# A change to a kernel

A Trainium2 kernel in raw Bass. Each change is traced through the code before it is run; then its result is given, and at the end why.

## The inputs

From the reference program:

~~~python
D_MODEL = 1024
BATCH = 1
SEQ = 512
DEPTH = 2
CHUNK = 64
QBLOCK = 128
HEAD_DIM = 64
EPS = 1e-6
H_FOX = 8
H_CHK = 8
N_LEFT_CHUNKS = 8
BAND = (N_LEFT_CHUNKS + 1) * CHUNK
REL_CLIP = 256
N_REL = CHUNK - 1 + REL_CLIP + 1
FORGET_BIAS = 3.0
H_SB = 8
H_MLA = 8
Q_LORA = 384
KV_LORA = 256
NOPE_DIM = 64
ROPE_DIM = 32
V_DIM = 64
ROPE_THETA = 10000.0
D_FF = 4 * D_MODEL
N_EVEN = (DEPTH + 1) // 2
N_ODD = DEPTH // 2
W_FOX = H_FOX * HEAD_DIM
W_CHK = H_CHK * HEAD_DIM
W_SB = H_SB * HEAD_DIM
W_MLA = H_MLA * V_DIM
SPLIT_AB = [W_FOX, W_FOX, W_FOX, H_FOX, W_CHK, W_CHK, W_CHK]
SPLIT_CD = [W_SB, W_SB, W_SB, Q_LORA, KV_LORA, ROPE_DIM]
IN_AB = sum(SPLIT_AB)
IN_CD = sum(SPLIT_CD)
MIX_AB = W_FOX + W_CHK
MIX_CD = W_SB + W_MLA
DEPTH_2 = 1
NORM_EPS = 1e-6
NEG_INF = -1e30
FORCE_SCORE = 1e9
DIFF_HEADS = 4
DIFF_VDIM = 2 * HEAD_DIM
DIFF_Q_BLOCK = 128
NSA_HEADS = 8
NSA_KV_GROUPS = 2
NSA_HPG = NSA_HEADS // NSA_KV_GROUPS
CMP_LEN = 32
CMP_STRIDE = 16
SEL_LEN = 64
WINDOW = 512
def setup_inputs(seed=0):
    out = dict(first_inputs(seed))
    for name, value in second_inputs(seed + 1).items():
        if name != "x":
            out[name + "_2"] = value
    return out
def setup_inputs(seed=0):
    import zlib
    import numpy as np
    out = dict(_drawn_inputs(seed))
    spreads = {}
    factors = {'rel_bias': 2.786,
     'q_norm': 8.0,
     'kv_norm': 5.384,
     'attn_norm_g_2': 4.949,
     'diff_subln_g_2': 7.46,
     'cmp_pe_k_2': 8.0,
     'cmp_pe_v_2': 3.51,
     'ffn_norm_g_2': 4.114,
     'final_norm_g_2': 2.808}
    for name, (base, spread) in spreads.items():
        noise = np.random.default_rng([zlib.crc32(name.encode()), seed]).standard_normal(out[name].shape)
        drawn = base * np.exp(spread * noise) if base else spread * noise
        out[name] = jnp.asarray(drawn.astype(out[name].dtype))
    for name, factor in factors.items():
        out[name] = (out[name] * factor).astype(out[name].dtype)
    return out
~~~

## The kernel

This version passes the check below. Parts that the changes do not touch are left out, as marked.

~~~python
from contextlib import ExitStack, contextmanager
import numpy as np
import concourse.bass as bass
from concourse import mybir
F32 = mybir.dt.float32
F32R = mybir.dt.float32r
I32 = mybir.dt.int32
ALU = mybir.AluOpType
ACT = mybir.ActivationFunctionType
X = mybir.AxisListType.X
P = 128
S = 512
# ... lines 13 to 15 left out
SLAB = 8 * P
HEAD = 64
# ... lines 18 to 30 left out
CQ = 2 * 32
# ... lines 32 to 42 left out
def columns(spec):
    at, out = 0, {}
    for name, width in spec:
        out[name] = slice(at, at + width)
# ... lines 47 to 98 left out
AB_AHEAD, AB_STEPS, HALF, TURN_AT = 30, 32, 3, 5
TABLES = {8: 0, 11: 1, 19: 2, 23: 3}
def units(items, low, high):
    at = 0
    for name, p, n in items:
        for j in range(n):
            if low <= at < high:
# ... lines 106 to 109 left out
def half(s, side):
    low = AB_AHEAD + (2 * s + side) * HALF
    return low, low + HALF
# ... lines 113 to 124 left out
def out_tile(n, kt):
    cuts = (0,) + OUT_CUTS[n] + (KT,)
    part = max(k for k in range(len(cuts)) if cuts[k] <= kt)
    name = "rest" if part == len(cuts) - 2 else "part%d" % part
    return name, n, kt - cuts[part], cuts[part + 1] - cuts[part]
# ... lines 130 to 132 left out
def is_late(name, p):
    return name[:4] in ("part", "rest") or (p >= 4 and name != "vt")
# ... lines 135 to 157 left out
E_GROUPS = [(6, (("q", 0), ("k", 0), ("v", 0), ("kc", 0))), (6, (("vc", 0), ("q", 1), ("k", 1), ("v", 1))),
            (8, (("mix", 0, (("q", 2), ("k", 2), ("v", 2))),)),
            (10, (("q", 3), ("mix", 1, (("k", 3), ("v", 3), ("ks", 0))))),
            (8, (("nq", 0), ("ng", 0), ("kw", 0), ("vs", 0), ("vw", 0))),
            (64, (("nq", 1), ("b", 0), ("b", 1), ("nq", 2), ("b", 2), ("b", 3), ("nq", 3),
# ... lines 163 to 167 left out
ROTATED = ("q", "k", "kc", "ks", "kw", "nq")
# ... lines 169 to 200 left out
E_ROPE = {}
for h in sorted(E_PLAN):
    for name, p, turn in ends_of(h):
        if name in ROTATED:
            E_ROPE[name, p] = len(E_ROPE) + 1
# ... lines 206 to 212 left out
FINAL = [(0, 1), (1, 2), (2, 4), (4, 6), (6, 7), (7, 8)]
def y_rows(y_out, n):
    low, high = FINAL[n]
    return y_out[low * P:high * P, :].rearrange("(j p) s -> p j s", p=P)
def build(nc, slabs, x_in, params_in, consts_in, pos1_in, pos2_in, rel_in, lam_in, y_out):
    n_slabs = slabs.shape[0]
    rel_rows = nc.dram_tensor("rel_rows", (8, E_LEN), F32, kind="Internal").ap()
    with ExitStack() as stack:
        def sb(name, shape, dt=F32, scope=stack):
            return scope.enter_context(nc.sbuf_tensor(name, [P] + list(shape), dt))
        def sem(name):
            return stack.enter_context(nc.semaphore(name))
        G = stack.enter_context(nc.psum_tensor("gemm_banks", [P, 3, S], F32))
        SC = stack.enter_context(nc.psum_tensor("score_banks", [P, 4, S], F32))
        OB = stack.enter_context(nc.psum_tensor("out_bank", [P, S], F32))
        x = sb("x", [KT, S])
        h_hi, h_lo = sb("h_hi", [KT, S], F32R), sb("h_lo", [KT, S], F32R)
# ... lines 230 to 236 stand in the diff
        q_t, k_t = sb("q_t", [2, S], F32, region), sb("k_t", [2, S], F32, region)
        region.close()
# ... lines 239 to 244 stand in the diff
        V, VT = sb("V", [2, NB, P]), sb("VT", [S])
        probs, turned = sb("probs", [2, 2, S]), sb("turned", [2, S])
        tmp = sb("tmp", [4, S])
        small = sb("small", [32])
        top, mass, share = sb("top", [2, 2]), sb("mass", [2, 2]), sb("share", [2, 2])
        wf = sb("wf", [KT, 40], F32R)
        tops, cmp_w, sub_g = sb("tops", [NB, 2]), sb("cmp_w", [NB, 2]), sb("sub_g", [1])
        neg_lam = sb("neg_lam", [1])
        rstd, rstd_in = sb("rstd", [S]), sb("rstd_in", [S])
        gain2 = sb("gain2", [KT])
        region = ExitStack()
        fox = sb("fox", [S], F32R, region)
        fox_of = sb("fox_of", [4, P], F32R, region)
        table, causal_ab = sb("table", [2, 2, S], F32, region), sb("causal_ab", [S], F32, region)
        lam_parts = sb("lam_parts", [S], F32, region)
        region.close()
        region = ExitStack()
        cn_hi, cn_lo = sb("cn_hi", [C_TILES, S], F32R, region), sb("cn_lo", [C_TILES, S], F32R, region)
        kr = sb("kr", [S], F32, region)
        inner = ExitStack()
        c_raw = sb("c_raw", [C_TILES, S], F32, inner)
# ... lines 266 to 272 stand in the diff
        gates = sb("gates", [NB, 24], F32, region)
        sc_c, pc = sb("sc_c", [NB, CQ], F32, region), sb("pc", [NB, CQ], F32, region)
        blk = sb("blk", [CMP_M, CC], F32, region)
        blk_hi, blk_lo = sb("blk_hi", [CMP_M, CC], F32R, region), sb("blk_lo", [CMP_M, CC], F32R, region)
        left = ExitStack()
        x2 = sb("x2", [2, S], F32, left)
        left.close()
        left = ExitStack()
        hs, hx, hidT = sb("hs", [256], F32, left), sb("hx", [2, CC], F32, left), sb("hidT", [2, CC], F32, left)
        left.close()
        region.close()
        region = ExitStack()
        m_first = sb("m_first", [KT, S], F32, region)
        g_b = sb("g_b", [KT, S], F32, region)
        del m_first
        region.close()
        region = ExitStack()
        m_hi, m_lo = sb("m_hi", [KT, S], F32R, region), sb("m_lo", [KT, S], F32R, region)
        region.close()
        hold = stack.enter_context(nc.sbuf_tensor("region_m", [P, 2 * KT * S + 4], F32))
        del hold
        region = ExitStack()
        sq, acc, acc2 = sb("sq", [2, S], F32, region), sb("acc", [S], F32, region), sb("acc2", [S], F32, region)
        region.close()
        region = ExitStack()
        soft = sb("soft", [2, 2, S], F32, region)
        region.close()
        region = ExitStack()
        sq_e, rs = sb("sq_e", [S], F32, region), sb("rs", [S], F32, region)
        pcT = sb("pcT", [2, S], F32, region)
        region.close()
        hold = stack.enter_context(nc.sbuf_tensor("region_n", [P, 4 * S], F32))
        del hold
# ... lines 306 to 318 left out
        swapped, rope_ready = sem("swapped"), sem("rope_ready")
# ... lines 320 to 334 left out
        scored, maxed, weighed = sem("scored"), sem("maxed"), sem("weighed")
# ... lines 336 to 338 left out
        block = stack.enter_context(nc.Block())
        marks = {}
        @block.sync
        def _(sp):
# ... lines 343 to 349 left out
            for cosine, pos_in in ((cos1, pos1_in), (cos2, pos2_in)):
# ... lines 351 to 358 left out
            for n in range(0, len(FINAL), 2):
                sp.wait_ge(y_ready, n + 1)
                sp.dma_start(y_rows(y_out, n), x[:, slice(*FINAL[n]), :]).then_inc(y_stored, 16)
            sp.wait_ge(y_stored, 16 * len(FINAL))
        @block.gpsimd
        def _(pool):
            with pool.Fori(0, n_slabs // 2) as i:
                for j in range(2):
                    for k in range(2):
                        part = slice(k * (SLAB // 2), (k + 1) * (SLAB // 2))
                        pool.wait_ge(slab_hi, i * 4 + (2 * j + k + 1))
                        pool.tensor_tensor(w_lo[:, j, part], raw[:, j, part], w_hi[:, j, part].bitcast(F32),
                                           ALU.subtract).then_inc(slab_split, 1)
            if n_slabs % 2:
                for k in range(2):
                    part = slice(k * (SLAB // 2), (k + 1) * (SLAB // 2))
                    pool.wait_ge(slab_hi, 2 * n_slabs + k - 1)
                    pool.tensor_tensor(w_lo[:, 0, part], raw[:, 0, part], w_hi[:, 0, part].bitcast(F32),
                                       ALU.subtract).then_inc(slab_split, 1)
        @block.tensor
        def _(pe):
# ... lines 380 to 384 left out
            def product(out, kt, width, rhs_hi, rhs_lo, first, last, col=None):
                col = kt * P if col is None else col
                w = slice(col, col + width)
                high, low = w_hi[:, c.slab.slot, w], w_lo[:, c.slab.slot, w]
                pe.matmul(out, high, rhs_hi, start=first, stop=False)
                pe.matmul(out, high, rhs_lo, start=False, stop=False)
                return pe.matmul(out, low, rhs_hi, start=False, stop=last)
# ... lines 392 to 405 left out
            def norm_sum(squares, sums=None, bank=1):
                c.acc.now += squares
                pe.wait_ge(acc_ready, c.acc.at())
                pe.matmul(OB[:, :] if bank else SC[:, 3, :], ones, (acc if sums is None else sums)[:, :], start=True,
                          stop=True).then_inc(norm_full, 1)
            pe.wait_ge(zeros_ready, 1)
            for n in range(5):
                pe.matmul(SC[:, 0, :], turned[:, 0, 0:P], turned[:, 0, :], start=True, stop=True)
# ... lines 414 to 423 left out
            for kt in range(KT):
                pe.matmul(OB[0:40, :], wf[:, kt, :], h_hi[:, kt, :], start=kt == 0, stop=False, skip_group_check=True)
                last = pe.matmul(OB[0:8, :], wf[:, kt, 0:8], h_lo[:, kt, :], start=False, stop=kt == KT - 1,
                                 skip_group_check=True)
# ... lines 428 to 447 left out
            def products(low, high):
                for name, p, j, n in units(AB_ITEMS, low, high):
# ... lines 450 to 466 left out
            def scores(s):
# ... lines 468 to 475 left out
                if p < 4:
                    for head in range(2):
                        rows = slice(HEAD * head, HEAD * (head + 1))
                        pe.matmul(SC[:, 2 * b + head, 0:w], fox_of[rows, p, :], fox[rows, 0:w],
                                  start=True, stop=False, skip_group_check=True)
                for head in range(2):
                    rows = slice(HEAD * head, HEAD * (head + 1))
                    pe.matmul(SC[:, 2 * b + head, 0:w], q_t[rows, p % 2, i * P:w], k_t[rows, p % 2, 0:w],
                              start=(p >= 4), stop=True, skip_group_check=True).then_inc(scored, 1)
# ... lines 485 to 492 left out
            def values(s):
# ... lines 494 to 499 left out
                for j in range(i + 1):
                    for head in range(2):
                        chans = slice(HEAD * head, HEAD * (head + 1))
                        last = pe.matmul(OB[chans, i * P:w], V[:, p % 2, j, chans],
                                         turned[:, head, j * P:(j + 1) * P], start=(j == 0), stop=(j == i),
                                         skip_group_check=True)
                        if j == i:
                            last.then_inc(valued, 1)
            def early_out(n, low, high):
# ... lines 509 to 511 left out
                for kt in range(low, high):
# ... lines 513 to 520 left out
                    last = pe.matmul(bank, low_w, u_hi[:, kt, :], start=False, stop=kt == KT - 1,
                                     skip_group_check=True)
# ... lines 523 to 591 left out
            def cd_products(tiles):
                for name, p, j, n in tiles:
# ... lines 594 to 599 left out
                    else:
                        bank = open_ring(at) if j == 0 else G[:, at, :]
                        if name[:4] in ("part", "rest"):
# ... lines 603 to 618 left out
            def cd_bias(s):
# ... lines 620 to 622 left out
                for head in range(2):
                    pe.matmul(SC[:, 2 * b + head, i * P:w], ident_r[:, :], strict_r[:, :], start=True, stop=False,
                              skip_group_check=True)
            def cd_scores(s):
                p, i, b, w = block_of(s)
                if p >= 4:
# ... lines 629 to 632 left out
                    for head in range(2):
                        q, k = ((QT, KTT), (QM, KM))[head]
                        pe.matmul(SC[:, 2 * b + head, 0:w], q[0:96, p % 2, i * P:w], k[0:96, p % 2, 0:w], start=True,
                                  stop=True, skip_group_check=True).then_inc(scored, 1)
# ... lines 637 to 639 left out
                for head in range(2):
                    rows = slice(HEAD * head, HEAD * (head + 1))
                    pe.matmul(SC[:, 2 * b + head, 0:w], q_t[rows, p % 2, i * P:w], k_t[rows, p % 2, 0:w], start=False,
                              stop=True, skip_group_check=True).then_inc(scored, 1)
            def cd_flip(s):
                p, i, b, w = block_of(s)
                pe.wait_ge(evened, cd_evened(s))
                for head in range(2):
                    for j in range(i + 1):
                        last = pe.transpose(SC[:, 2 * b + head, j * P:(j + 1) * P],
                                            probs[:, b, head, j * P:(j + 1) * P], ident)
                last.then_inc(flipped, 1)
            def cd_values(s):
# ... lines 653 to 658 left out
                for j in range(i + 1):
                    for head in range(2):
                        chans = slice(HEAD * head, HEAD * (head + 1))
                        last = pe.matmul(OB[chans, i * P:w], V[:, p % 2, j, chans],
                                         turned[:, head, j * P:(j + 1) * P], start=(j == 0), stop=(j == i),
                                         skip_group_check=True)
# ... lines 665 to 693 left out
            def e_tile(name, p, j, n):
# ... lines 695 to 700 left out
                if name == "w1":
                    if j == 0:
                        pe.wait_ge(blk_lo_ready, p + 1)
                    cols = slice(unit % 8 * P, unit % 8 * P + 256)
                    high, low = w_hi[:, c.slab.slot, cols], w_lo[:, c.slab.slot, cols]
                    pe.matmul(bank[0:CC, 0:256], blk_hi[:, j, :], high, start=(j == 0), stop=False)
                    pe.matmul(bank[0:CC, 0:256], blk_lo[:, j, :], high, start=False, stop=False)
                    last = pe.matmul(bank[0:CC, 0:256], blk_hi[:, j, :], low, start=False, stop=(j == n - 1))
# ... lines 709 to 725 left out
            def e_turn(name, p):
# ... lines 727 to 739 left out
                elif name == "w2":
                    pe.wait_ge(hid_ready, p + 1)
                    w2 = PC[("w2_k", "w2_v")[p]].start
                    for t in range(2):
                        cols = params[:, w2 + HEAD * t:w2 + HEAD * (t + 1)]
                        if p == 0:
                            last = pe.matmul(bank[0:HEAD, 0:CC], cols, hidT[:, t, :], start=(t == 0), stop=(t == 1))
                    for g in range(2 * p):
                        for t in range(2):
                            cols = params[:, w2 + HEAD * t:w2 + HEAD * (t + 1)]
                            last = pe.matmul(bank[0:CMP_BLOCKS, HEAD * g:HEAD * (g + 1)],
                                             hidT[:, t, CMP_BLOCKS * g:CMP_BLOCKS * (g + 1)], cols,
                                             start=(t == 0), stop=(t == 1))
                elif name == "ns":
                    pe.wait_ge(sub_sq, p + 1)
                    last = pe.matmul(bank, ones, sq_e[:, :], start=True, stop=True)
                elif name == "cs":
# ... lines 757 to 764 stand in the diff
                        last = pe.transpose(bank[0:CQ, i * P:(i + 1) * P], pc[:, i, :], ident)
                close_ring(last, at, name, p)
            def e_half(h):
                for name, p, j, n in E_PLAN.get(h, ()):
                    if n == 1:
                        e_turn(name, p)
                    else:
                        e_tile(name, p, j, n)
            def e_scores(s):
                p, i, br, w = e_step(s)
# ... lines 775 to 790 stand in the diff
                pe.wait_ge(evened, 112 + (s + 1 if s < DIFF_STEPS else 2 * (s + 1) - DIFF_STEPS))
                for head in range(1 if br == 0 else 2):
                    for j in range(i + 1):
                        last = pe.transpose(SC[:, 2 * b + head, j * P:(j + 1) * P],
                                            probs[:, b, head, j * P:(j + 1) * P], ident)
                last.then_inc(flipped, 1)
            def e_compressed(s):
                p, i, br, w = e_step(s)
                if br == 1:
                    if i == 0:
                        pe.wait_ge(gemm_free, max(done["pct", p], done["w2", 1]))
# ... lines 802 to 806 left out
                    pe.matmul(OB[:, i * P:w], V_cmp[:, :], pcT[:, p % 2, i * P:w], start=True, stop=False,
                              skip_group_check=True)
            def e_values(s):
                p, i, br, w = e_step(s)
                pe.wait_ge(taken, E_BASE + s + 1)
                if br == 0:
# ... lines 813 to 817 left out
                    for j in range(i + 1):
                        last = pe.matmul(OB[:, i * P:w], V[:, p % 2, j, :], turned[:, 0, j * P:(j + 1) * P],
                                         start=(j == 0), stop=(j == i), skip_group_check=True)
                    last.then_inc(valued, 1)
                    return
                if p == 0 and i == 0:
                    pe.wait_ge(gemm_free, done[("vst", "vwt")[br - 1], 0])
                for j in range(i + 1):
                    for head in range(2):
                        chans = slice(HEAD * head, HEAD * (head + 1))
                        last = pe.matmul(OB[chans, i * P:w], (V_sel, V_win)[br - 1][:, j, chans],
                                         turned[:, head, j * P:(j + 1) * P], start=False, stop=(br == 2 and j == i),
                                         skip_group_check=True)
# ... lines 831 to 879 left out
        def _(act):
            c = Counts()
            def split(off=2):
# ... lines 883 to 887 left out
                for k in range(2):
                    part = slice(k * (SLAB // 2), (k + 1) * (SLAB // 2))
                    act.activation(w_hi[:, m % 2, part], raw[:, m % 2, part], ACT.Copy).then_inc(slab_hi, 1)
# ... lines 891 to 894 left out
            def link(ins):
                ins.then_inc(act_step, 1)
                c.link.now += 1
                act.wait_ge(act_step, c.link.at())
# ... lines 899 to 934 left out
            def residual(j, gains, more=None):
# ... lines 936 to 938 left out
                if more is not None:
# ... lines 940 to 954 left out
            def products(low, high):
                for name, p, j, n in units(AB_ITEMS, low, high):
# ... lines 957 to 961 left out
            def weigh(s, w):
# ... lines 963 to 966 left out
                for head in range(2):
                    act.activation(probs[:, b, head, 0:w], SC[:, 2 * b + head, 0:w], ACT.Exp,
                                   bias=top[:, b, head:head + 1], scale=-1.0,
                                   accum_out=mass[:, b, head:head + 1]).then_inc(weighed, 1)
            def even(s, w, need):
                b = s % 2
                act.wait_ge(shared, need)
# ... lines 974 to 1097 left out
            def soften(s):
                if s < STICK_STEPS:
                    b, w = s % 2, (s % 4 + 1) * P
                    z, part = SC[:, 2 * b:2 * b + 2, 0:w], soft[:, b, :, 0:w]
                    act.wait_ge(scored, 2 * (AB_STEPS + s + 1))
# ... lines 1103 to 1110 left out
                if s < STICK_STEPS:
                    act.activation(c_raw[:, 0:2, 0:w], z, ACT.Relu)
                    act.activation(part, part, ACT.Ln, bias=ones[:, 0:1]).then_inc(softened, 1)
# ... lines 1114 to 1152 left out
            def windows(src, kv):
                for g in range(2):
                    rows = slice(64 * g, 64 * g + 64)
                    act.activation(x2[0:64, g, :], src[rows, :], ACT.Copy).then_inc(x2_ready, 1)
                    act.activation(x2[64:128, g, 0:S - 1], src[rows, 1:S], ACT.Copy).then_inc(x2_ready, 1)
# ... lines 1158 to 1160 left out
            def e_late(name, p):
                if name == "kc":
                    act.wait_ge(rope_ready, E_ROPE["kc", 0])
# ... lines 1164 to 1186 left out
            def e_swaps(h):
                for name, p, turn in ends_of(h):
                    if name in ROTATED:
                        n = E_ROPE[name, p]
                        act.wait_ge(gemm_free, taken_out[name, p])
                        if n > 2:
                            act.wait_ge(rope_ready, n - 2)
# ... lines 1194 to 1301 left out
            for n in range(len(FINAL)):
                if n % 2:
                    act.wait_ge(y_ready, n + 1)
                    act.dma_start(y_rows(y_out, n), x[:, slice(*FINAL[n]), :]).then_inc(y_stored, 16)
            act.wait_ge(y_stored, 16 * len(FINAL))
        @block.vector
        def _(dve):
            c = Counts()
            def link(ins):
                ins.then_inc(dve_step, 1)
                c.link.now += 1
                dve.wait_ge(dve_step, c.link.at())
# ... lines 1314 to 1318 left out
            def move(dst, rows=slice(0, P), cols=slice(0, S)):
                dve.tensor_copy(dst, result(rows, cols)).then_inc(gemm_free, 1)
# ... lines 1321 to 1331 left out
            def add_square(first, sums=None):
# ... lines 1333 to 1336 left out
                else:
                    dve.wait_ge(acc_ready, c.acc.at())
                    dve.tensor_tensor(sums[:, :], sums[:, :], sq[:, c.acc.slot, :], ALU.add).then_inc(acc_ready, 1)
                c.acc.now += 1
            def gained(j, gains):
                dve.wait_ge(act_hi, c.hi.at(1))
                c.hi.now += 1
                dve.scalar_tensor_tensor(h_lo[:, j, :], x[:, j, :], gains[:, j:j + 1], h_hi[:, j, :].bitcast(F32),
                                         ALU.mult, ALU.subtract).then_inc(act_lo, 1)
# ... lines 1346 to 1348 left out
            def normed(src, gain, dst, factor):
                dve.scalar_tensor_tensor(dst, src, gain, factor[:, :], ALU.mult, ALU.mult).then_inc(h32_ready, 1)
                c.h32.now += 1
                dve.wait_ge(h32_ready, c.h32.at())
            def norm_tiles(src, gains, hi, lo, tiles):
                g = PC[gains].start
                normed(src[:, 0, :], params[:, g:g + 1], tmp[:, 0, :], rstd_in)
                for j in range(tiles):
# ... lines 1357 to 1359 left out
                    dve.tensor_tensor(lo[:, j, :], tmp[:, j % 2, :], hi[:, j, :].bitcast(F32),
                                      ALU.subtract).then_inc(act_lo, 1)
# ... lines 1362 to 1364 left out
            def mean(width, tile, bank=1):
                dve.wait_ge(norm_full, c.norm.at(1))
                c.norm.now += 1
                dve.tensor_scalar(tile[:, :], OB[:, :] if bank else SC[:, 3, :], 1.0 / width, EPS, ALU.mult,
                                  ALU.add).then_inc(mean_ready, 1)
                dve.wait_ge(rstd_ready, c.rstd.at(1))
                c.rstd.now += 1
            def add_out(gains=None, beside=lambda j: None, more=False, squares=True, last_apart=False, banks=None):
# ... lines 1373 to 1377 left out
                for j in range(KT):
# ... lines 1379 to 1381 left out
                    dve.tensor_tensor(x[:, j, :], bank, x[:, j, :], ALU.add).then_inc(gemm_free, 1)
# ... lines 1383 to 1426 left out
            dve.tensor_tensor(wf[:, :, 32:40], forget, wf[:, :, 0:8].bitcast(F32), ALU.subtract).then_inc(forget_split, 1)
# ... lines 1428 to 1431 left out
            for j in range(1, KT):
# ... lines 1433 to 1435 left out
                dve.tensor_tensor(acc[:, :], (acc if j > 1 else g_b[:, 0, :])[:, :], g_b[:, j, :],
                                  ALU.add).then_inc(acc_ready, 2 if j == 1 else 1)
# ... lines 1438 to 1469 left out
            def maxima(s, w, masks):
                b = s % 2
                dve.wait_ge(scored, 2 * (s + 1))
# ... lines 1473 to 1484 left out
            def take(s):
# ... lines 1486 to 1489 left out
                dve.tensor_copy(turned[:, :, 0:w], SC[:, 2 * b:2 * b + 2, 0:w]).then_inc(taken, 1)
# ... lines 1491 to 1494 left out
            def mixed(p):
                dve.wait_ge(act_hi, c.hi.at(p + 1))
                dve.tensor_tensor(u_lo[:, p, :], OB[:, :], u_hi[:, p, :].bitcast(F32),
                                  ALU.subtract).then_inc(act_lo, 1)
            def bias_table(s):
                if s - 2 in TABLES:
                    n = TABLES[s - 2]
                    dve.wait_ge(t_landed, 16 * (n + 1))
                    dve.tensor_tensor(table[:, n % 2, :, 0:P], table[:, n % 2, :, 0:P],
                                      consts[:, CO["chunk"]][:, ::-1].unsqueeze(1).to_broadcast([P, 2, P]),
                                      ALU.add).then_inc(t_ready, 1)
# ... lines 1506 to 1509 left out
            dve.tensor_tensor_scan(tmp[0:8, 2, :], tmp[0:8, 1, :], tmp[0:8, 3, :], 0.0, ALU.add, ALU.add).then_inc(fox_ready, 1)
# ... lines 1511 to 1513 left out
            dve.tensor_tensor(fox[32:40, :], tmp[0:8, 2, :], fox[0:8, :].bitcast(F32), ALU.subtract).then_inc(fox_ready, 1)
            evacuated(2 * KT, 3 * KT)
            def tables_begun():
# ... lines 1517 to 1520 left out
                dve.tensor_reduce(small[:, 0:2], prods, X, ALU.add).then_inc(lam_in_ready, 1)
                dve.wait_ge(rel_landed, 16)
                rows = table[0:8, 1, :, :].rearrange("p a b -> p (a b)")
                dve.tensor_copy(rows[:, 0:65], rel[:, 0:1].to_broadcast([8, 65])).then_inc(rel_ready, 1)
                dve.tensor_copy(rows[:, 65:385], rel).then_inc(rel_ready, 1)
                dve.tensor_copy(rows[:, 385:E_LEN], rel[:, N_REL - 1:N_REL].to_broadcast([8, E_LEN - 385])).then_inc(rel_ready, 1)
            rel = turned[0:8, 1, 0:N_REL]
            evacuated(3 * KT, AB_AHEAD)
            for s in range(AB_STEPS + 1):
# ... lines 1530 to 1542 left out
                if s == 2:
                    dve.wait_ge(lam_exp, 1)
                    dve.scalar_tensor_tensor(neg_lam[:, :], small[:, 3:4], -LAM_INIT, small[:, 2:3], ALU.add, ALU.subtract)
# ... lines 1546 to 1559 left out
            def split_u(j, s):
                dve.wait_ge(act_hi, c.hi.at(1))
                dve.tensor_tensor(u_lo[:, j, :], tmp[:, 2 + s, :], u_hi[:, j, :].bitcast(F32),
                                  ALU.subtract).then_inc(act_lo, 1)
# ... lines 1564 to 1592 left out
            dve.tensor_tensor(tmp[0:32, 2, :], bank[0:32, :], cos1[0:32, :], ALU.mult)
            link(dve.tensor_tensor(tmp[0:32, 3, :], bank[32:64, :], sin1[32:64, :], ALU.mult))
            dve.tensor_tensor(kr[0:32, :], tmp[0:32, 2, :], tmp[0:32, 3, :], ALU.add).then_inc(gemm_free, 1)
# ... lines 1596 to 1600 left out
            def cd_evacuated(tiles):
                for name, p, j, n in tiles:
# ... lines 1603 to 1607 left out
                    if name[:4] == "part":
                        last = dve.tensor_tensor(x[:, p, :], bank, x[:, p, :], ALU.add)
# ... lines 1610 to 1612 left out
                    if p >= 4 and name != "vt":
                        dve.wait_ge(scored, 64 + 8 * (p - 1))
# ... lines 1615 to 1624 left out
                    elif name[0] == "c":
                        head = int(name[1])
                        dve.tensor_copy((KTT, KM)[head][0:64, p % 2, :], bank[0:64, :])
                        last = dve.tensor_copy(VT[64 * head:64 * head + 64, :], bank[64:128, :])
                    else:
                        dst = (QT, QM)[int(name[1])][:, p % 2, :]
                        dve.scalar_tensor_tensor(tmp[64:96, 3, :], bank[96:128, :], MLA_SCALE, sin1[96:128, :], ALU.mult,
                                                 ALU.mult)
                        dve.scalar_tensor_tensor(dst[0:96, :], bank[0:96, :], MLA_SCALE, cos1[0:96, :], ALU.mult,
                                                 ALU.mult).then_inc(gemm_free, 1)
                        dve.wait_ge(gemm_free, c.gemm.at())
                        dve.tensor_tensor(dst[64:96, :], dst[64:96, :], tmp[64:96, 3, :], ALU.add).then_inc(q_ready, 1)
# ... lines 1637 to 1639 left out
            def stick(s):
                b, w = s % 2, (s % 4 + 1) * P
                z = SC[:, 2 * b:2 * b + 2, 0:w]
                dve.wait_ge(softened, s + 1)
                for head in range(2):
                    back = soft[:, b, head, 0:w][:, ::-1]
                    last = dve.tensor_tensor_scan(back, back, c_raw[:, head, 0:w][:, ::-1], 0.0, ALU.add, ALU.add)
                link(last)
                dve.tensor_tensor(probs[:, b, :, 0:w], z, soft[:, b, :, 0:w], ALU.subtract).then_inc(maxed, 1)
            def cd_take(s):
# ... lines 1650 to 1653 left out
                dve.tensor_copy(turned[:, :, 0:w], SC[:, 2 * b:2 * b + 2, 0:w]).then_inc(taken, 1)
# ... lines 1655 to 1658 left out
            def cd_mixed(p):
                dve.wait_ge(act_hi, c.hi.at(p + 1))
                dve.tensor_tensor(u_lo[:, p, :], OB[:, :], u_hi[:, p, :].bitcast(F32),
                                  ALU.subtract).then_inc(act_lo, 1)
            def shared_keys(par):
                dve.wait_ge(scored, 64 + 2 * (12 + 4 * par))
                dve.tensor_copy(KTT[64:96, par, :], kr[0:32, :])
# ... lines 1666 to 1673 left out
            link(dve.memset(cos1[0:64, :], 1.0))
# ... lines 1675 to 1700 left out
            def second_block(j):
                if j == 1:
                    wide_mask(sin1, "causal")
                if j == 3:
                    dve.memset(kcmp[:, :], 0.0)
# ... lines 1706 to 1709 left out
            dve.tensor_tensor(rstd[:, :], SC[:, 3, :], tmp[:, 2, :], ALU.mult).then_inc(mean_ready, 1)
# ... lines 1711 to 1714 left out
            for table2 in (cos2, sin2):
# ... lines 1716 to 1720 left out
            def e_blocks(kv):
                dve.wait_ge(x2_ready, 4 * (kv + 1))
                dve.tensor_tensor(
                    blk[:, :, :].rearrange("p m (g c) -> p m g c", g=2), window,
                    params[:, PC[("pe_k", "pe_v")[kv]]].unsqueeze(2).unsqueeze(3).to_broadcast([P, CMP_M, 2, CMP_BLOCKS]),
                    ALU.add).then_inc(blk_ready, 1)
            def e_blocks_low(kv):
                dve.wait_ge(blk_hi_ready, kv + 1)
                dve.tensor_tensor(blk_lo[:, :, :], blk[:, :, :], blk_hi[:, :, :].bitcast(F32),
                                  ALU.subtract).then_inc(blk_lo_ready, 1)
            def e_third(name, p):
                if name == "kc":
                    e_blocks(0)
                elif name == "ns":
                    dve.wait_ge(act_hi, c.hi.at(p + 1))
                    dve.tensor_tensor(u_lo[:, p, :], sq_e[:, :], u_hi[:, p, :].bitcast(F32),
                                      ALU.subtract).then_inc(act_lo, 1)
# ... lines 1738 to 1749 stand in the diff
                    link(dve.reciprocal(hidT[:, :, :], hidT[:, :, :]))
                    dve.tensor_tensor(hidT[:, :, :], hidT[:, :, :], hx[:, :, :], ALU.mult).then_inc(hid_ready, 1)
                elif name == "gt":
                    dve.wait_ge(gate_exp, 1)
                    link(dve.tensor_scalar(gates[:, :, :], gates[:, :, :], 1.0, None, ALU.add))
                    link(dve.reciprocal(gates[:, :, :], gates[:, :, :]))
                elif name == "cs":
                    p4 = pc[:, :, :].rearrange("p i (h c) -> p i h c", h=2)
                    keep = consts[:, CO["cmp_keep"]].rearrange("p (i c) -> p i c", i=NB)
                    dve.wait_ge(pc_exp, p + 1)
                    link(dve.tensor_reduce(tops[:, :, :], p4, X, ALU.add))
# ... lines 1761 to 1770 left out
            def e_first(name, p, turn):
# ... lines 1772 to 1778 left out
                if name in ROTATED and E_ROPE[name, p] > 2:
                    dve.wait_ge(swapped, E_ROPE[name, p] - 2)
                dve.wait_ge(gemm_full, c.gemm.at(1))
                c.gemm.now += 1
                if name in ROTATED:
                    scale = QK_SCALE if name in ("q", "nq") else 1.0
                    dve.scalar_tensor_tensor(tmp[:, E_ROPE[name, p] % 2, :], bank, -scale, sin2[:, :], ALU.mult, ALU.mult)
                    last = dve.scalar_tensor_tensor(rotated(name, p), bank, scale, cos2[:, :], ALU.mult, ALU.mult)
# ... lines 1787 to 1801 left out
                elif name == "w2" and p == 0:
                    dve.tensor_copy(kcmp[0:64, 0:CMP_BLOCKS], bank[0:64, 0:CMP_BLOCKS])
                    last = dve.tensor_copy(kcmp[64:128, 32:32 + CMP_BLOCKS], bank[0:64, CMP_BLOCKS:CC])
                elif name == "w2":
                    dve.tensor_copy(V_cmp[0:CMP_BLOCKS, 0:HEAD], bank[0:CMP_BLOCKS, 0:HEAD])
                    last = dve.tensor_copy(V_cmp[32:32 + CMP_BLOCKS, HEAD:P], bank[0:CMP_BLOCKS, HEAD:P])
                elif name == "ns":
                    last = dve.tensor_scalar(rs[:, :], bank, 1.0 / P, EPS, ALU.mult, ALU.add)
                elif name == "cs":
                    neg = consts[:, CO["cmp_neg"]].rearrange("p (i c) -> p i c", i=NB)
                    last = dve.tensor_tensor(sc_c[:, :, :].rearrange("p i (h c) -> p i h c", h=2),
                                             bank[:, 0:NB * CQ].rearrange("p (i h c) -> p i h c", i=NB, h=2),
                                             neg.unsqueeze(2).to_broadcast([P, NB, 2, 32]), ALU.add)
                elif name == "pct":
                    last = dve.tensor_copy(pcT[0:CQ, p % 2, :], bank[0:CQ, :])
                last.then_inc(gemm_free, 1)
                dve.wait_ge(gemm_free, c.gemm.at())
                if name == "cs":
                    s4 = sc_c[:, :, :].rearrange("p i (h c) -> p i h c", h=2)
                    link(dve.tensor_reduce(tops[:, :, :], s4, X, ALU.max))
                    dve.tensor_tensor(s4, s4, tops[:, :, :].unsqueeze(3).to_broadcast([P, NB, 2, 32]),
                                      ALU.subtract).then_inc(logits_ready, 1)
            def e_half(h):
                for name, p, turn in ends_of(h - 3):
                    if name == "kc":
# ... lines 1827 to 1839 left out
            def e_take(s):
                p, i, br, w = e_step(s)
# ... lines 1842 to 1845 left out
                if br == 0:
                    last = dve.tensor_copy(turned[:, 0, 0:w], SC[:, 2 * b, 0:w])
                else:
                    last = dve.tensor_copy(turned[:, :, 0:w], SC[:, 2 * b:2 * b + 2, 0:w])
                last.then_inc(taken, 1)
            def e_shares(s):
                p, i, br, w = e_step(s)
# ... lines 1853 to 1855 left out
                if br == 0:
                    last = dve.tensor_scalar(share[:, b, 1:2], share[:, b, 1:2], neg_lam[:, :], None, ALU.mult)
                else:
                    at = 8 * br + p
                    last = dve.tensor_tensor(share[:, b, :], share[:, b, :], gates[:, i, at:at + 5:4], ALU.mult)
                last.then_inc(shared, 1)
            def e_combine(s):
                b, w = s % 2, e_step(s)[3]
                dve.wait_ge(halved, s + 1)
                dve.scalar_tensor_tensor(probs[:, b, 0, 0:w], probs[:, b, 0, 0:w], share[:, b, 0:1], probs[:, b, 1, 0:w],
                                         ALU.mult, ALU.add).then_inc(evened, 1)
            def e_mixed(p):
                dve.wait_ge(act_hi, c.hi.at(4 + p + 1))
                dve.tensor_tensor(u_lo[:, 4 + p, :], OB[:, :], u_hi[:, 4 + p, :].bitcast(F32),
                                  ALU.subtract).then_inc(act_lo, 1)
# ... lines 1871 to 1877 left out
            for s in range(E_STEPS + 1):
                if s < E_STEPS:
                    maxima(E_BASE + s, e_step(s)[3], [sin1[:, S - e_step(s)[3]:S]] * 2)
# ... lines 1881 to 1896 left out
            for n in range(KT):
# ... lines 1898 to 1906 left out
                link(dve.tensor_tensor(tmp[:, 2, :], tmp[:, 2, :], tmp[:, 3, :], ALU.add))
                link(dve.tensor_scalar(m_hi[:, n, :], tmp[:, 2, :], 1.0, None, ALU.mult))
                dve.tensor_tensor(m_lo[:, n, :], tmp[:, 2, :], m_hi[:, n, :].bitcast(F32),
                                  ALU.subtract).then_inc(act_lo, 1)
# ... lines 1911 to 1933 left out
            for low, high in FINAL:
                dve.tensor_tensor(x[:, low:high, :], g_b[:, low:high, :],
                                  rstd[:, :].unsqueeze(1).to_broadcast([P, high - low, S]), ALU.mult).then_inc(y_ready, 1)
# ... lines 1937 to 1944 left out
def pack_slabs(a):
    def column_tiles(w, n=None):
        return [slab(w[:, j:j + P]) for j in range(0, w.shape[1], P)]
    def heads(w, at):
        return [slab(w[:, at + 512 * part + P * p:at + 512 * part + P * (p + 1)])
# ... lines 1950 to 2074 left out
~~~

## The check

Each version is built for the chip and then run in the instruction-level simulator with its race detector on. The run must end, and the outputs must be finite and agree with the reference within bounds. A version can fail by a data race, a semaphore race, a deadlock, NaN or inf, wrong values, a read of memory that it has not written, or a refusal by the build. The simulator fills memory that was never written with NaN and refuses most reads of bytes that still belong to an earlier tile.

## Change 1, to the kernel above

~~~diff
--- before.py
+++ after.py
@@ -230,7 +230,11 @@
         u_hi, u_lo = sb("u_hi", [KT, S], F32R), sb("u_lo", [KT, S], F32R)
         raw = sb("raw", [2, SLAB])
         w_hi, w_lo = sb("w_hi", [2, SLAB], F32R), sb("w_lo", [2, SLAB], F32R)
-        cos1, sin1, cos2, sin2 = (sb(n, [S]) for n in ("cos1", "sin1", "cos2", "sin2"))
+        region = ExitStack()
+        cos1, sin1 = sb("cos1", [S], F32, region), sb("sin1", [S], F32, region)
+        region.close()
+        k_sel_hi, k_win_hi = sb("k_sel_hi", [S], F32R), sb("k_win_hi", [S], F32R)
+        cos2, sin2 = sb("cos2", [S]), sb("sin2", [S])
         consts, params = sb("consts", [N_CONST]), sb("params", [N_PARAM])
         ident_r, strict_r = sb("ident_r", [P], F32R), sb("strict_r", [P], F32R)
         region = ExitStack()
@@ -239,6 +243,10 @@
         region = ExitStack()
         QT, KTT = sb("QT", [2, S], F32, region), sb("KT", [2, S], F32, region)
         QM, KM = sb("QM", [2, S], F32, region), sb("KM", [2, S], F32, region)
+        region.close()
+        region = ExitStack()
+        QT_lo, KT_lo = sb("QT_lo", [2, S], F32R, region), sb("KT_lo", [2, S], F32R, region)
+        QT_hi, KT_hi = sb("QT_hi", [2, S], F32R, region), sb("KT_hi", [2, S], F32R, region)
         region.close()
         hold = stack.enter_context(nc.sbuf_tensor("region_qk", [P, 8 * S], F32))
         del hold
@@ -266,7 +274,10 @@
         inner.close()
         region.close()
         region = ExitStack()
-        k_sel, k_win = sb("k_sel", [S], F32, region), sb("k_win", [S], F32, region)
+        left = ExitStack()
+        k_sel, k_win = sb("k_sel", [S], F32, left), sb("k_win", [S], F32, left)
+        left.close()
+        k_sel_lo, k_win_lo = sb("k_sel_lo", [S], F32R, region), sb("k_win_lo", [S], F32R, region)
         V_sel, V_win = sb("V_sel", [NB, P], F32, region), sb("V_win", [NB, P], F32, region)
         kcmp, V_cmp = sb("kcmp", [CQ], F32, region), sb("V_cmp", [P], F32, region)
         o_raw = sb("o_raw", [S], F32, region)
@@ -757,8 +768,10 @@
                     pe.wait_ge(rope_ready, E_ROPE["nq", p])
                     pe.wait_ge(gemm_free, done["w2", 0])
                     for i in range(NB):
-                        last = pe.matmul(bank[:, i * CQ:(i + 1) * CQ], QT[:, p % 2, i * P:(i + 1) * P], kcmp[:, :],
-                                         start=True, stop=True)
+                        pe.matmul(bank[:, i * CQ:(i + 1) * CQ], QT_hi[:, p % 2, i * P:(i + 1) * P].bitcast(F32),
+                                  kcmp[:, :], start=True, stop=False)
+                        last = pe.matmul(bank[:, i * CQ:(i + 1) * CQ], QT_lo[:, p % 2, i * P:(i + 1) * P].bitcast(F32),
+                                         kcmp[:, :], start=False, stop=True)
                 elif name == "pct":
                     pe.wait_ge(pc_ready, p + 1)
                     for i in range(NB):
@@ -775,16 +788,21 @@
                 if s >= 2:
                     pe.wait_ge(taken, E_BASE + s - 1)
                 if br == 0:
-                    keys, need = KTT[:, p % 2, :], max(E_ROPE["q", p], E_ROPE["k", p])
+                    keys, need = (KT_hi[:, p % 2, :], KT_lo[:, p % 2, :]), max(E_ROPE["q", p], E_ROPE["k", p])
                 else:
-                    keys = (k_sel, k_win)[br - 1][:, :]
+                    keys = ((k_sel_hi[:, :], k_sel_lo[:, :]), (k_win_hi[:, :], k_win_lo[:, :]))[br - 1]
                     need = max(E_ROPE["nq", p], E_ROPE[("ks", "kw")[br - 1], 0])
                 if i == 0:
                     pe.wait_ge(rope_ready, need)
-                for head in range(2):
-                    rows = slice(HEAD * head, HEAD * (head + 1))
-                    pe.matmul(SC[:, 2 * (s % 2) + head, 0:w], QT[rows, p % 2, i * P:w], keys[rows, 0:w], start=True,
-                              stop=True, skip_group_check=True).then_inc(scored, 1)
+                n = max(w, 2 * P)
+                for queries, part in ((QT_hi, 0), (QT_hi, 1), (QT_lo, 0)):
+                    for head in range(2):
+                        rows = slice(HEAD * head, HEAD * (head + 1))
+                        last = pe.matmul(SC[:, 2 * (s % 2) + head, 0:n], queries[rows, p % 2, i * P:w],
+                                         keys[part][rows, 0:n], start=(queries is QT_hi and part == 0),
+                                         stop=queries is QT_lo, skip_group_check=True)
+                        if queries is QT_lo:
+                            last.then_inc(scored, 1)
             def e_flip(s):
                 p, i, br, w = e_step(s)
                 b = s % 2
@@ -1738,12 +1756,23 @@
             def rotated(name, p):
                 return {"q": QT[:, p % 2, :], "nq": QT[:, p % 2, :], "k": KTT[:, p % 2, :], "ks": k_sel[:, :],
                         "kw": k_win[:, :], "kc": sq_e[:, :]}[name]
+            def parts_of(name, p):
+                return {"q": (QT_hi[:, p % 2, :], QT_lo[:, p % 2, :]), "nq": (QT_hi[:, p % 2, :], QT_lo[:, p % 2, :]),
+                        "k": (KT_hi[:, p % 2, :], KT_lo[:, p % 2, :]), "ks": (k_sel_hi[:, :], k_sel_lo[:, :]),
+                        "kw": (k_win_hi[:, :], k_win_lo[:, :])}[name]
             def e_second(name, p):
                 if name in ROTATED:
                     n = E_ROPE[name, p]
                     dve.wait_ge(swapped, n)
                     dst = rotated(name, p)
-                    dve.tensor_tensor(dst, dst, tmp[:, 2 + n % 2, :], ALU.add).then_inc(rope_ready, 1)
+                    added = dve.tensor_tensor(dst, dst, tmp[:, 2 + n % 2, :], ALU.add)
+                    if name == "kc":
+                        added.then_inc(rope_ready, 1)
+                    else:
+                        high, low = parts_of(name, p)
+                        link(added)
+                        link(dve.tensor_copy(high, dst))
+                        dve.tensor_tensor(low, dst, high.bitcast(F32), ALU.subtract).then_inc(rope_ready, 1)
                 elif name == "tk":
                     dve.wait_ge(hid_exp, p + 1)
                     link(dve.tensor_scalar(hidT[:, :, :], hidT[:, :, :], 1.0, None, ALU.add))
~~~

### Trace

1. The hunks in order.
 - Hunk 1: `cos1, sin1` move into a region that closes at once, then `k_sel_hi, k_win_hi` ([S] F32R each) are allocated; `cos2, sin2` follow.
 - Hunk 2: a second overlay of the QT/KTT/QM/KM area holds `QT_lo, KT_lo, QT_hi, KT_hi`, before the `region_qk` hold of 8·S words.
 - Hunk 3: `k_sel, k_win` go into an inner region that closes, and `k_sel_lo, k_win_lo` come after it.
 - Hunk 4: "cs" becomes two fp32 matmuls per block, hi then lo.
 - Hunk 5: `e_scores` becomes three F32R products per head, with moving width `n = max(w, 2 * P)`.
 - Hunk 6: `e_second` adds the rotated halves, links, copies to `high`, links, writes `low`, then increments `rope_ready`.

2. Addresses in hunk 2. QT, KTT, QM, KM take [0,2S), [2S,4S), [4S,6S), [6S,8S) words. The second overlay places QT_lo on QT, KT_lo on KTT, QT_hi on QM and KT_hi on KM, 8·S words again, so the hold still covers it. `dve.tensor_tensor(low, dst, high.bitcast(F32), ALU.subtract)` therefore writes over its own input `dst`, in place and element for element. The high part is in other bytes. The input and output patterns are identical, so no element is read after a different element overwrites it. The shape is sound.

3. Does QT_hi overwrite QM while second-layer work of the previous block still reads it? `cd_scores` reads QT/KTT for head 0 and QM/KM for head 1 in the same step, and both matmuls increment `scored`. QT was already rewritten for "q" 0, so that write must follow the CD scores in the earlier code too; `e_first` waits for `gemm_full` before it writes. The Trainium skill's TensorE page says matmuls start and complete in program order, so a wait for a matmul issued after the CD scores covers QM. The `gemm_full` wait ahead of the "q" 0 write is such a wait, since that tile's matmuls are issued after the CD part.

4. Hunk 3. `k_sel_lo` lands on `k_sel` and `k_win_lo` on `k_win`: the same in-place pattern with the same 2·S words, so V_sel and what follows keep their places. The high parts are elsewhere, in hunk 1's bytes. "ks" and "kw" occur once each (p = 0), so neither is rewritten afterwards.

5. Hunk 6, order on VectorE. `link(added)` increments `dve_step` and waits; `link(dve.tensor_copy(high, dst))` does the same; the subtract then reads both and carries `rope_ready`. Each read-after-write has a wait, which the Trainium skill's VectorE page requires. "kc" keeps its single add into `sq_e` and its increment. `rope_ready` still rises by one per rotated tile, so the values in `E_ROPE` stand. `parts_of` has no "kc" key and is not called for it. This closes.

6. Hunk 4. Per block i: start=True into columns i·64 to i·64+63, then start=False on the same columns. The PSUM page of the Trainium skill says a starting matmul clears bits over the whole bank, not data. Block 0's pair is finished before block 1 starts, so block 1's clear harms nothing: no later matmul accumulates into block 0. hi + lo restores the full fp32 query. `rope_ready` ≥ `E_ROPE["nq", p]` follows both parts. This closes.

7. Hunk 5. For i = 0, w = 128, n = 256: the moving operand is `keys[part][rows, 0:256]`, all written by the full-width rotation, and the output is `SC[:, bank, 0:256]`, inside one 512-word bank. For i = 3, n = 512, exactly the bank. Per head the order is hi·hi (start), hi·lo, lo·hi (stop); the heads use different banks, so neither start clears the other. Only the last product increments `scored`, once per head, two per step as before. Extra columns 128:256 at i = 0 are not read, since readers use `0:w`. The bank wait `taken, E_BASE + s - 1` still precedes the writes. This closes.

8. Hunk 1. `region.close()` frees cos1 and sin1 before `k_sel_hi, k_win_hi` of the same size are taken, so these two share the bytes: in allocation order k_sel_hi on cos1 and k_win_hi on sin1. Are both tables dead by the time of "ks" and "kw"? As rotation tables cos1 and sin1 serve the CD part (`cos1[0:32, :]`, `sin1[96:128, :]`).

9. But sin1 has a second life. `second_block` does `if j == 1: wide_mask(sin1, "causal")`, which fills sin1 with the causal mask for the E attention. The E loop then reads it at every step: `maxima(E_BASE + s, e_step(s)[3], [sin1[:, S - e_step(s)[3]:S]] * 2)`. The diff changes neither line and gives the mask no other buffer.

10. Which comes first, the overwrite or the mask reads? In a br = 2 step with i = 0, `e_scores` waits for `need = max(E_ROPE["nq", p], E_ROPE["kw", 0])`. Reaching that value means `tensor_copy(high, dst)` for "kw" has already written k_win_hi over all 512 columns. `maxima` for the same step waits `scored, 2 * (s + 1)`, so it runs after those scores and hence after the overwrite. For w = 128 it reads `sin1[:, 384:512]`, which now holds rotated window keys for positions 384 to 511. For w = 512 it reads the whole key tile.

11. Could the mask be refilled in between? It cannot without destroying k_win_hi, which every br = 2 step still reads as its moving operand through the last head pair. The two uses need the same bytes during the same steps, so no hidden refill saves both.

12. The effect. The mask operand should bar the future keys of the diagonal block. It now carries ordinary key numbers of moderate size, so future positions are admitted and allowed scores are altered as well. The body of `maxima` is left out, but its mask argument is plainly wrong. Values stay finite. Every br = 2 step is hit, as is any step of another branch after "kw".

13. Is it caught as a race instead? The mask read and the k_win_hi write are both on VectorE, and the write is followed by `link`'s wait, so they are ordered. PE reads of k_win_hi follow `rope_ready`. The bytes are written, so no NaN fill is met. A refusal for reading sin1 over another tensor's data is conceivable, but these are statically overlaid names, and the printed lines show no such ownership tracking.

14. Weighing. Certain on every schedule: k_win_hi replaces the causal mask in sin1 while `maxima` keeps using it, giving finite wrong attention in the window branch. Less likely is a report of the same overlap as a stale read. The unseen QM guard ranks last. The forecast is wrong values.

Verdict before the run: it gives wrong values (chance of passing: 4 in 100).

### Result

The version read memory that it had not written, or went out of bounds.

~~~text
RuntimeError: Attempt to read data for sbuf tensor sin1 (id: 15) accessed memory that's potentially conflicting with
  - k_win_hi (line 222, 
~~~

## Trying a fix

Steps 9 and 10 already found the overlap: the message's `sin1` is the causal mask that `maxima` reads, and its conflicting `k_win_hi` is the window-key tile. The `id: 15` belongs to `sin1`; the cut `line 222` belongs to `k_win_hi`. The mask needs exclusive bytes.

~~~diff
--- before.py
+++ after.py
@@ -232,8 +232,8 @@
         w_hi, w_lo = sb("w_hi", [2, SLAB], F32R), sb("w_lo", [2, SLAB], F32R)
         region = ExitStack()
-        cos1, sin1 = sb("cos1", [S], F32, region), sb("sin1", [S], F32, region)
+        cos1 = sb("cos1", [S], F32, region)
         region.close()
-        k_sel_hi, k_win_hi = sb("k_sel_hi", [S], F32R), sb("k_win_hi", [S], F32R)
-        cos2, sin2 = sb("cos2", [S]), sb("sin2", [S])
+        k_sel_hi = sb("k_sel_hi", [S], F32R)
+        sin1, cos2, sin2 = sb("sin1", [S]), sb("cos2", [S]), sb("sin2", [S])
         consts, params = sb("consts", [N_CONST]), sb("params", [N_PARAM])
         ident_r, strict_r = sb("ident_r", [P], F32R), sb("strict_r", [P], F32R)
@@ -279,4 +279,5 @@
         left.close()
         k_sel_lo, k_win_lo = sb("k_sel_lo", [S], F32R, region), sb("k_win_lo", [S], F32R, region)
+        k_win_hi = sb("k_win_hi", [S], F32R, region)
         V_sel, V_win = sb("V_sel", [NB, P], F32, region), sb("V_win", [NB, P], F32, region)
         kcmp, V_cmp = sb("kcmp", [CQ], F32, region), sb("V_cmp", [P], F32, region)
~~~

`sin1` keeps its own 512 words, while `k_win_hi` joins the region covered by `region_m`. With 31 compressed blocks, `CC` likely 62 and `CMP_M` likely 16, that region grows from about 7360 to 7872 words, below 8196, so the following allocations stay put. The long-lived tiles end near word 3872, before `g_b` at 4096. Remaining risks are an unseen late use of `cos1` under `k_sel_hi`, a shifted short-lived tile, and the unseen QM guard. Chance of passing: 77 in 100.

The patched version passed the check.

The pass confirms that the refusal came from `k_win_hi` lying on `sin1`; it does not show what the values would have been, and the patched version was not run on a chip. The patch cures the fault: it gives up only the sharing of bytes between `k_win_hi` and `sin1`, and no part of the new products. The forecast's space total rests on left-out constants, as its "likely" says. No other place needs mending: `k_sel_hi` stays on `cos1` and passes.

## Why change 1 failed

The deciding rule is the check's: the simulator "refuses most reads of bytes that still belong to an earlier tile". It looks at who wrote the bytes last, so a wait that orders the write before the read does not help. Before the change `sin1` had bytes of its own, and the refill as a mask met no other tensor.

A chip would be harmed too (not run): the code puts key values where the causal mask is read, so finite wrong attention is expected.

The trace in hindsight. The addresses and order of steps 8 to 11 hold. The false step is 13: "the printed lines show no such ownership tracking". It called a refusal conceivable but set it aside, although the check as printed names exactly that refusal. That was enough to put the refusal before any comparison of values, so step 14 ranked the two the wrong way round.

Step 12's account of the values describes what the data would do unchecked; no run shows it.

Step 8 also asked about `cos1`, and no later step closed that half. The patched version still lays `k_sel_hi` on `cos1`. The QM guard that step 3 left open is likewise unchanged there: `QT_hi` keeps its place, and the version passes.

To carry over. When a new tensor is laid over a closed region, list every later read through the old name, including a reuse such as a table refilled as a mask. If the new tensor is written before such a read and the bytes are not written again through the old name in between, this simulator refuses most such reads before any values are compared.
